# A change to a kernel

A Trainium2 kernel in Tile for eight cores. Each change is traced through the code before it is run; then its result is given, and at the end why.

## The inputs

From the reference program:

~~~python
D_MODEL = 2048
BATCH = 1
SEQ = 256
DEPTH = 1
N_HEADS = 8
HEAD_DIM = 128
ATTN_W = N_HEADS * HEAD_DIM
MOBA_BLOCK = 256
MOBA_TOPK = 3
Q_CHUNK = 64
POOL_WINDOWS = (2, 4, 8, 16)
POOL_GROUPS = len(POOL_WINDOWS)
POOL_W = 1024
POOL_GW = POOL_W // POOL_GROUPS
IN_W = 3 * ATTN_W + POOL_W
N_BRANCH = 2
D_FF = 5632
CONV_W = 3
ROPE_THETA = 10000.0
EPS = 1e-6
NEG = -1e30
kernel_name = "hybrid_moba_pool_convffn_block"
_drawn_inputs = setup_float32
def setup_float32(seed: int = 0) -> dict:
    key = jax.random.key(0)
    ks = jax.random.split(key, 20)
    nrm = lambda k, shape, s: jax.random.normal(k, shape, jnp.float32) * s
    L = DEPTH
    return {
        "x": nrm(ks[0], (BATCH, SEQ, D_MODEL), 1.0),
        "c": nrm(ks[1], (BATCH, D_MODEL), 1.0),
        "w_ada": nrm(ks[2], (L, D_MODEL, 6 * D_MODEL), 0.1 * D_MODEL ** -0.5),
        "b_ada": nrm(ks[3], (L, 6 * D_MODEL), 0.02),
        "norm_mix_g": 1.0 + nrm(ks[4], (L, D_MODEL), 0.02),
        "w_in": nrm(ks[5], (L, D_MODEL, IN_W), D_MODEL ** -0.5),
        "q_norm_g": 1.0 + nrm(ks[6], (L, HEAD_DIM), 0.02),
        "k_norm_g": 1.0 + nrm(ks[7], (L, HEAD_DIM), 0.02),
        "w_pool_grp": nrm(ks[8], (L, POOL_GROUPS, POOL_GW, POOL_GW), POOL_GW ** -0.5),
        "pool_scale": 1.0 + nrm(ks[9], (L, POOL_W), 0.02),
        "w_attn_br": nrm(ks[10], (L, ATTN_W, D_MODEL), ATTN_W ** -0.5),
        "w_pool_br": nrm(ks[11], (L, POOL_W, D_MODEL), POOL_W ** -0.5),
        "w_gate": nrm(ks[12], (L, D_MODEL, N_BRANCH * D_MODEL), D_MODEL ** -0.5),
        "b_gate": nrm(ks[13], (L, N_BRANCH * D_MODEL), 0.02),
        "w_o": nrm(ks[14], (L, D_MODEL, D_MODEL), D_MODEL ** -0.5),
        "norm_ffn_g": 1.0 + nrm(ks[15], (L, D_MODEL), 0.02),
        "w_up": nrm(ks[16], (L, D_MODEL, 2 * D_FF), D_MODEL ** -0.5),
        "conv_w": nrm(ks[17], (L, CONV_W, 2 * D_FF), CONV_W ** -0.5),
        "conv_b": nrm(ks[18], (L, 2 * D_FF), 0.02),
        "w_down": nrm(ks[19], (L, D_FF, D_MODEL), D_FF ** -0.5),
    }
def setup_float32(seed=0):
    import zlib
    import numpy as np
    out = dict(_drawn_inputs(seed))
    spreads = {}
    factors = {'b_ada': 3.54,
     'norm_mix_g': 8.0,
     'q_norm_g': 8.0,
     'k_norm_g': 8.0,
     'pool_scale': 28.126,
     'w_attn_br': 7.155,
     'w_gate': 4.617,
     'b_gate': 40.801,
     'norm_ffn_g': 24.214,
     'conv_b': 26.253}
    for name, (base, spread) in spreads.items():
        noise = np.random.default_rng([zlib.crc32(name.encode()), seed]).standard_normal(out[name].shape)
        drawn = base * np.exp(spread * noise) if base else spread * noise
        out[name] = __import__('jax').numpy.asarray(drawn.astype(out[name].dtype))
    for name, factor in factors.items():
        out[name] = (out[name] * factor).astype(out[name].dtype)
    return out
def setup_inputs():
    return {k: jnp.asarray(v).astype(jnp.bfloat16) for k, v in setup_float32(0).items()}
~~~

## The kernel

This version passes the check below.

~~~python
import numpy as np
import ml_dtypes
import concourse.bass as bass
from concourse.libnrt import PhysicalAddress
from concourse.replica_groups import get_dma_mask_from_physical, get_hbm_peer, logical_to_physical_core_id
from concourse import mybir
AX = ("core_a", "core_b", "hbm")
BF = mybir.dt.bfloat16
F32 = mybir.dt.float32
ACT = mybir.ActivationFunctionType
ALU = mybir.AluOpType
X = mybir.AxisListType.X
GROUPS = [list(range(8))]
EPS = 1e-6
D = 2048
def input_shard_spec():
    return {
        "w_in": (None, "hbm", None),
        "x": (None, None, AX),
        "norm_mix_g": (None, AX),
        "norm_ffn_g": (None, AX),
        "w_attn_br": (None, None, AX),
        "w_pool_br": (None, None, AX),
        "w_o": (None, None, AX),
        "w_down": (None, None, AX),
        "w_pool_grp": (None, ("core_a", "core_b"), None, "hbm"),
        "pool_scale": (None, AX),
    }
def _constants():
    s = np.arange(256)
    inv = 10000.0 ** (-np.arange(64, dtype=np.float32) / 64)
    ang = s.astype(np.float32)[:, None] * inv[None, :]
    rope = np.stack([np.cos(ang), np.sin(ang)], 1).astype(np.float32)
    rope = rope.reshape(2, 128, 2, 64).transpose(1, 0, 2, 3).reshape(128, 256)
    pools = []
    for w in (2, 4, 8, 16):
        m = np.zeros((128, 272), np.float32)
        for c in range(272):
            t, n = (c, w) if c < 256 else (c - 256, min(c - 255, w))
            m[max(0, t - w + 1):t + 1, c] = 1.0 / n
            if t < 128:
                m[t, c] -= 1.0
        pools.append(m)
    pools = np.stack(pools).astype(ml_dtypes.bfloat16)
    return np.ascontiguousarray(rope.astype(np.float16)), pools
def kernel(tc, ins, outs):
    nc = tc.nc
    PE, V, S, G, SP = nc.tensor, nc.vector, nc.scalar, nc.gpsimd, nc.sync
    rope_np, pool_np = _constants()
    rope_d = nc.inline_tensor(rope_np, name="rope_tab")
    pool_d = nc.inline_tensor(pool_np, name="pool_tab")
    pida = S.snap(S.partition_id())
    pidg = G.snap(G.partition_id())
    pidg2 = G.snap(pidg // 2)
    from contextlib import ExitStack
    with ExitStack() as es:
        wp = es.enter_context(tc.sbuf_pool(name="wp", bufs=1))
        cp = es.enter_context(tc.sbuf_pool(name="cp", bufs=1))
        gp = es.enter_context(tc.sbuf_pool(name="gp", bufs=1))
        tp = es.enter_context(tc.sbuf_pool(name="tp", bufs=3))
        ps = es.enter_context(tc.psum_pool(name="ps", bufs=1))
        es.enter_context(tc.manual_schedule())
        def bank(shape, dtype, name, tag="small"):
            return ps.tile(shape, dtype, name=name, tag=tag, bufs=4)
        def tmp(name, shape=(128, 256), dtype=F32):
            return tp.tile(list(shape), dtype, name=name, tag="t1k", bufs=13)
        stream = []
        window = 1000000
        def wait_for(d, earlier):
            tc.add_manual_dep(
                d.ins, earlier.ins.name,
                mybir.DependencyInfo(mybir.DependencyClass.Sync, mybir.DependencyReason.DATA),
                reason="order")
        def stream_dma(out, in_, window=window):
            d = SP.dma_start(out=out, in_=in_)
            size = int(np.prod(out.shape)) * 2
            cum = (stream[-1][1] if stream else 0) + size
            done = [i for i, c in stream if cum - c >= window]
            if done:
                tc.add_manual_dep(
                    d.ins, done[-1].ins.name,
                    mybir.DependencyInfo(mybir.DependencyClass.Sync, mybir.DependencyReason.DATA),
                    reason="pace")
            stream.append((d, cum))
            return d
        xrow = cp.tile([128, 2, 256], BF, name="xrow")
        S.dma_start(out=xrow[:], in_=ins["x"][0].rearrange("(t p) c -> p t c", p=128))
        va = cp.tile([30, 128], BF, name="va")
        S.dma_start(out=va[0:16, :], in_=ins["c"][0].rearrange("(k p) -> k p", p=128))
        wgrp = cp.tile([128, 2, 128], BF, name="wgrp")
        S.dma_start(out=wgrp[:], in_=ins["w_pool_grp"][0, 0].rearrange("(p k) d -> p k d", k=2))
        im = cp.tile([128, 256], BF, name="im")
        identb, maskb = im[:, 0:128], im[:, 128:256]
        G.memset(im[:], 0.0)
        G.affine_select(identb, identb, [[-1, 128]], ALU.not_equal, 1.0, 0, 1)
        G.affine_select(maskb, maskb, [[-1, 128]], ALU.is_ge, -1e30, 0, 1)
        bada = ins["b_ada"][0].rearrange("(f r j c) -> f r j c", f=6, r=8, j=2)
        for j in range(2):
            S.dma_start(out=va[16 + 6 * j:22 + 6 * j, :], in_=bada[:, bass.ds(pida, 1), j, :].rearrange("f r c -> (f r) c"))
        S.dma_start(out=va[28:30, :], in_=ins["norm_mix_g"][0].rearrange("(j c) -> j c", j=2))
        slots = dict(tag="w", bufs=11)
        ada = ins["w_ada"][0].rearrange("(k p) (f r c) -> p k f r c", p=128, f=6, r=8)
        win = ins["w_in"][0].rearrange("(k p) (f r c) -> p k f r c", p=128, f=4, r=4)
        wgt = ins["w_gate"][0].rearrange("(k p) (f r c) -> p k f r c", p=128, f=2, r=8)
        wup = ins["w_up"][0].rearrange("(k p) (f r c) -> p k f r c", p=128, f=2, r=8)
        def sl(v, k0, k1, f, who=None, c0=None, c1=None):
            return v[:, k0:k1, f, bass.ds(pid if who is None else who, 1), c0:c1].rearrange("p k r c -> p k (r c)")
        def wtile(name, shape):
            return wp.tile(shape, BF, name=name, **slots)
        ada1, w_in, w_u, w_gate, w_o, w_dn = [], [], [], [], [], []
        wpb = wp.tile([128, 8, 256], BF, name="wpb")
        wpbv = ins["w_pool_br"][0].rearrange("(k p) c -> p k c", p=128)
        stream_dma(wpb[:, 0:4, :], wpbv[:, 0:4, :])
        pid = SP.snap(SP.partition_id())
        pid2 = SP.snap(pid // 2)
        pidp = PE.snap(PE.partition_id())
        hb = PE.snap(pidp % 2)
        half4, own, oth = PE.snap(hb * 4), PE.snap(hb * 128), PE.snap(128 - hb * 128)
        for ch in range(4):
            t = wtile(f"ada1_{ch}", [128, 4, 2, 256])
            for f in range(2):
                stream_dma(t[:, :, f, :], sl(ada, 4 * ch, 4 * ch + 4, f))
            ada1.append(t)
        KORD = (0, 2, 4, 6, 1, 3, 5, 7)
        for ch in range(4):
            t = wtile(f"win_{ch}", [128, 2, 4, 256])
            for i in range(2):
                stream_dma(t[:, i, :, :], win[:, KORD[2 * ch + i], :, bass.ds(pid2, 1), :].rearrange("p f r c -> p f (r c)"))
            w_in.append(t)
        def load_halves(t, v, after=None, at=0):
            for q in range(2):
                d = stream_dma(t[:, 4 * q:4 * q + 4, :], v[:, 4 * q:4 * q + 4, :])
                if after is not None and q == at:
                    wait_for(d, after)
        def load_gate(f, h, qs, after=None):
            if qs[0] == 0:
                w_gate.append(wtile(f"wg_{f}{h}", [128, 8, 256]))
            for q in qs:
                d = stream_dma(w_gate[-1][:, 4 * q:4 * q + 4, :], sl(wgt, 8 * h + 4 * q, 8 * h + 4 * q + 4, f))
                if after is not None and q == qs[0]:
                    wait_for(d, after)
        load_gate(1, 0, (0, 1))
        load_gate(1, 1, (0,))
        wab = []
        ada2 = {}
        def load_ada2(f, h, after=None, at=0):
            t = wtile(f"ada2_{f}_{h}", [128, 8, 256])
            load_halves(t, sl(ada, 8 * h, 8 * h + 8, f), after, at)
            ada2.setdefault(f, []).append(t)
        def load_after_projection(after):
            load_gate(1, 1, (1,), after)
            for h in range(2):
                load_gate(0, h, (0, 1))
            stream_dma(wpb[:, 4:8, :], wpbv[:, 4:8, :])
            wab.append(wtile("wab", [128, 8, 256]))
            load_halves(wab[0], ins["w_attn_br"][0].rearrange("(k p) c -> p k c", p=128))
            for h in range(2):
                t = wtile(f"w_o{h}", [128, 8, 256])
                load_halves(t, ins["w_o"][0].rearrange("(k p) c -> p k c", p=128)[:, 8 * h:8 * h + 8, :])
                w_o.append(t)
            load_ada2(2, 0)
        r2b = [cp.tile([128, 258], F32, name=f"r2_{i}") for i in range(6)]
        identf = cp.tile([128, 128], F32, name="identf")
        V.tensor_copy(identf[:], identb)
        onesf = cp.tile([128, 128], F32, name="onesf")
        G.memset(onesf[:], 1.0)
        epsb = cp.tile([128, 1], F32, name="epsb")
        G.memset(epsb[:], EPS)
        mhalf = cp.tile([128, 4], F32, name="mhalf")
        G.memset(mhalf[:], -0.5)
        with tc.collective(replica_groups=GROUPS, sems=24, shared_outs=[]) as cc:
            sems = list(cc.sems)
            def exchange(dst, src, **pattern):
                sem = sems.pop(0)
                cc.shared_outs = [*cc.shared_outs, dst]
                n = cc.remote_dma_broadcast_einops(dst, src, remote_sem=sem, **pattern)
                cc.wait_inc(sem, n, acquire=[dst])
            def gather(dst, src):
                exchange(dst, src, repeat="R p f -> S p R f")
            def rstd_from(ssq, n, width, name):
                m = cp.tile([128, width], F32, name=name + "m")
                V.tensor_scalar(m[:], ssq, 1.0 / n, EPS, ALU.mult, ALU.add)
                r = cp.tile([128, width], F32, name=name)
                G.tensor_tensor(r[:], m[:], mhalf[:, 0:width], ALU.pow)
                return r
            xsq = tmp("xsq")
            ssx = cp.tile([128, 2], F32, name="ssx")
            for t in range(2):
                V.scalar_tensor_tensor(xsq[:], xrow[:, t, :], 1.0, xrow[:, t, :], ALU.mult, ALU.mult, accum_out=ssx[:, t:t + 1])
            ssxa = gp.tile([128, 8, 2], F32, name="ssxa")
            gather(ssxa[:], ssx[:])
            gqkr = cp.tile([1, 256], BF, name="gqkr")
            G.dma_start(out=gqkr[:, 0:128], in_=ins["q_norm_g"][:, :])
            G.dma_start(out=gqkr[:, 128:256], in_=ins["k_norm_g"][:, :])
            onesb = cp.tile([1, 128], BF, name="onesb")
            G.memset(onesb[:], 1.0)
            pt = bank([128, 30], BF, "pt")
            PE.transpose(pt[:], va[:], identb[0:30, 0:30])
            vaT = cp.tile([128, 30], F32, name="vaT")
            V.tensor_copy(vaT[:], pt[:])
            th = cp.tile([128, 16], F32, name="th")
            S.activation(th[:], vaT[:, 0:16], ACT.Tanh, scale=0.5)
            cs2 = cp.tile([128, 16], F32, name="cs2")
            V.scalar_tensor_tensor(cs2[:], th[:], 1.0, vaT[:, 0:16], ALU.add, ALU.mult)
            cs = cp.tile([128, 16], BF, name="cs")
            V.tensor_scalar(cs[:], cs2[:], 0.5, None, ALU.mult)
            ssxs = cp.tile([128, 2], F32, name="ssxs")
            V.tensor_reduce(ssxs[:], ssxa[:].rearrange("p r f -> p f r"), X, ALU.add)
            rx = rstd_from(ssxs[:], D, 2, "rx")
            xh = cp.tile([128, 2, 256], F32, name="xh", tag="c2k", bufs=6)
            for t in range(2):
                V.tensor_scalar(xh[:, t, :], xrow[:, t, :], rx[:, t:t + 1], None, ALU.mult)
            pm = bank([128, 16], F32, "pm")
            for k in range(12):
                for i in range(4):
                    f, j = divmod(i, 2)
                    PE.matmul(pm[:, i:i + 1], ada1[k // 4][:, k % 4, f, 128 * j:128 * j + 128], cs[:, k:k + 1],
                              start=(k == 0 and i == 0), stop=False, skip_group_check=True)
            phx = []
            for j in range(2):
                p = bank([128, 256], F32, "phx")
                for t in range(2):
                    PE.transpose(p[:, 128 * t:128 * t + 128], xh[:, t, 128 * j:128 * j + 128], identf[:])
                phx.append(p)
            for k in range(12, 16):
                for i in range(4):
                    f, j = divmod(i, 2)
                    PE.matmul(pm[:, i:i + 1], ada1[k // 4][:, k % 4, f, 128 * j:128 * j + 128], cs[:, k:k + 1],
                              start=False, stop=(k == 15), skip_group_check=True)
            mod = cp.tile([128, 6, 2], F32, name="mod")
            biasv = vaT[:, 16:28].rearrange("p (j f) -> p f j", j=2)
            V.tensor_tensor(mod[:, 0:2, :], pm[:, 0:4].rearrange("p (f j) -> p f j", j=2), biasv[:, 0:2, :], ALU.add)
            a1 = cp.tile([128, 2], F32, name="a1")
            V.scalar_tensor_tensor(a1[:], mod[:, 1, :], 1.0, vaT[:, 28:30], ALU.add, ALU.mult)
            def warm(n):
                p = bank([128, 256], F32, "warm", "acc")
                for _ in range(n):
                    PE.matmul(p[:], identb, im[:], start=True, stop=True)
            hT = []
            for j in range(2):
                hs = cp.tile([128, 256], BF, name=f"hs{j}")
                V.tensor_scalar(hs[:], phx[j][:], a1[:, j:j + 1], mod[:, 0, j:j + 1], ALU.mult, ALU.add)
                h = gp.tile([128, 8, 256], BF, name=f"hT{j}", tag=f"hT{j}", bufs=1)
                gather(h[:], hs[:])
                hT.append(h)
            gqk = bank([128, 2, 128], F32, "gqk")
            PE.matmul(gqk[:].rearrange("p q c -> p (q c)"), onesb[:], gqkr[:], start=True, stop=True)
            xT = cp.tile([128, 2, 256], F32, name="xT")
            pxt = bank([128, 2, 256], BF, "pxt")
            for j in range(2):
                for t in range(2):
                    PE.transpose(pxt[:, j, 128 * t:128 * t + 128], xrow[:, t, 128 * j:128 * j + 128], identb)
            S.copy(xT[:], pxt[:])
            warm(12)
            ropet = cp.tile([128, 2, 2, 64], mybir.dt.float16, name="ropet")
            G.dma_start(out=ropet[:], in_=rope_d[:, :].rearrange("p (t w c) -> p t w c", t=2, w=2))
            mpool = cp.tile([128, 272], BF, name="mpool")
            G.dma_start(out=mpool[:], in_=pool_d[bass.ds(pidg2, 1), :, :].rearrange("r p s -> p (r s)"))
            vb = cp.tile([7, 128], BF, name="vb")
            bg = ins["b_gate"][0].rearrange("(f r j c) -> f r j c", f=2, r=8, j=2)
            for j in range(2):
                G.dma_start(out=vb[2 * j:2 * j + 2, :], in_=bg[:, bass.ds(pidg, 1), j, :].rearrange("f r c -> (f r) c"))
            G.dma_start(out=vb[4:6, :], in_=ins["norm_ffn_g"][0].rearrange("(j c) -> j c", j=2))
            G.dma_start(out=vb[6:7, :], in_=ins["pool_scale"][:, :])
            def proj_psum(n, name, tag):
                return [bank([128, n], F32, f"{name}{t}", tag) for t in range(2)]
            p_oth, p_own, pu = proj_psum(384, "poth", "acc"), proj_psum(384, "pown", "acc"), proj_psum(256, "pu", "small")
            def proj(p, n, w3, i0, i1):
                for i in range(i0, i1):
                    R, j = divmod(KORD[i], 2)
                    for t in range(2):
                        lt = hT[j][:, bass.ds(half4 + R, 1), 128 * t:128 * t + 128].rearrange("p r s -> p (r s)")
                        PE.matmul(p[t][:].rearrange("p (f c) -> p f c", f=n), lt, w3(i), start=(i == 0), stop=(i == 7))
            def w_qkv(off):
                return lambda i: w_in[i // 2][:, i % 2, 0:3, bass.ds(off, 128)]
            for i0 in (0, 4):
                proj(p_oth, 3, w_qkv(oth), i0, i0 + 4)
                proj(p_own, 3, w_qkv(own), i0, i0 + 4)
            proj(pu, 1, lambda i: w_in[i // 2][:, i % 2, 3:4, :], 0, 8)
            def to_peer(dst, src):
                sem = sems.pop(0)
                cc.shared_outs = [*cc.shared_outs, dst]
                for arm in tc.SwitchCoreId([mybir.EngineType.Pool]):
                    nbr = get_hbm_peer(arm.pa)
                    cc.remote_dma(dst, src, remote_sem=sem, pid=nbr.peer_pid, routing_id=nbr.peer_routing_id,
                                  dma_engine_mask=nbr.peer_dma_mask)
                cc.wait_inc(sem, 16, acquire=[dst])
            sqk = cp.tile([128, 2, 256], F32, name="sqk", tag="c2k", bufs=6)
            S.copy(sqk[:, 0, :], p_oth[0][:, 0:256])
            sqkd = V.tensor_copy(sqk[:, 1, :], p_oth[1][:, 0:256])
            gqkp = gp.tile([128, 2, 256], F32, name="gqkp")
            to_peer(gqkp[:], sqk[:])
            load_after_projection(sqkd)
            CG = cp.tile([128, 2, 2, 128], F32, name="CG", tag="c2k", bufs=6)
            SG = cp.tile([128, 2, 2, 128], F32, name="SG", tag="c2k", bufs=6)
            for q in range(2):
                for hf in range(2):
                    a, b = slice(64 * hf, 64 * hf + 64), slice(64 - 64 * hf, 128 - 64 * hf)
                    V.tensor_tensor(CG[:, :, q, a], ropet[:, :, 0, :], gqk[:, q:q + 1, a].broadcast_to([128, 2, 64]), ALU.mult)
                    V.tensor_tensor(SG[:, :, q, a], ropet[:, :, 1, :], gqk[:, q:q + 1, b].broadcast_to([128, 2, 64]), ALU.mult)
            svu = cp.tile([128, 2, 384], BF, name="svu", tag="gt", bufs=2)
            for t in range(2):
                S.copy(svu[:, t, 0:128], p_oth[t][:, 256:384])
            ssq = cp.tile([128, 4], F32, name="ssq")
            vrow = cp.tile([128, 2, 128], BF, name="vrow")
            urow = cp.tile([128, 2, 256], BF, name="urow")
            qk = cp.tile([128, 2, 2, 128], F32, name="qk", tag="c2k", bufs=6)
            qraw = cp.tile([128, 2, 256], F32, name="qraw", tag="c2k", bufs=6)
            tab = cp.tile([128, 2], F32, name="tab")
            S.activation(tab[:, 0:1], epsb[:], ACT.Sqrt)
            vown = cp.tile([128, 2, 128], F32, name="vown")
            for t in range(2):
                S.copy(vown[:, t, :], p_own[t][:, 256:384])
            for t in range(2):
                V.tensor_tensor(qraw[:, t, :], p_own[t][:, 0:256], gqkp[:, t, :], ALU.add)
                for q in range(2):
                    S.activation(xsq[:, 0:128], qraw[:, t, 128 * q:128 * q + 128], ACT.Square, accum_out=ssq[:, 2 * t + q:2 * t + q + 1])
            rqkm = cp.tile([128, 4], F32, name="rqkm")
            S.activation(rqkm[:], ssq[:], ACT.Sqrt, bias=epsb[:], scale=1.0 / 128)
            for t in range(2):
                S.copy(svu[:, t, 128:384], pu[t][:])
            S.activation(tab[:, 1:2], epsb[:], ACT.Exp)
            for t in range(2):
                pq = qraw[:, t, :].rearrange("p (q h c) -> p q h c", q=2, h=2)
                ra = tmp("ra", (128, 2, 128))
                V.tensor_tensor(ra[:], qraw[:, t, :].rearrange("p (q c) -> p q c", q=2), CG[:, t, :, :], ALU.mult)
                rb = tmp("rb", (128, 2, 128))
                V.tensor_tensor(rb[:, :, 0:64], pq[:, :, 1, :], SG[:, t, :, 0:64], ALU.mult)
                V.tensor_tensor(rb[:, :, 64:128], pq[:, :, 0, :], SG[:, t, :, 64:128], ALU.mult)
                e = (G, V)[t]
                e.tensor_tensor(qk[:, t, :, 0:64], ra[:, :, 0:64], rb[:, :, 0:64], ALU.subtract)
                e.tensor_tensor(qk[:, t, :, 64:128], ra[:, :, 64:128], rb[:, :, 64:128], ALU.add)
            gvu = gp.tile([128, 2, 384], BF, name="gvu")
            to_peer(gvu[:], svu[:])
            vc = cp.tile([4, 2, 704], BF, name="vc")
            vcr = cp.tile([4, 2, 64], BF, name="vcr")
            cw = ins["conv_w"][0].rearrange("j (f r c) -> j f r c", f=2, r=8)
            cb = ins["conv_b"].rearrange("o (f r c) -> o f r c", f=2, r=8)
            for (v, c0, c1) in ((vc, 0, 704), (vcr, 0, 64)):
                G.dma_start(out=v[0:3, :, :], in_=cw[:, :, bass.ds(pidg, 1), c0:c1].rearrange("j f r c -> j f (r c)"))
                G.dma_start(out=v[3:4, :, :], in_=cb[:, :, bass.ds(pidg, 1), c0:c1].rearrange("o f r c -> o f (r c)"))
            rqk = cp.tile([128, 4], F32, name="rqk")
            V.reciprocal(rqk[:], rqkm[:])
            qs = cp.tile([128, 2], F32, name="qs")
            for t in (1, 0):
                V.tensor_scalar(qk[:, t, 1, :], qk[:, t, 1, :], rqk[:, 2 * t + 1:2 * t + 2], None, ALU.mult)
            for t in range(2):
                V.tensor_scalar(qs[:, t:t + 1], rqk[:, 2 * t:2 * t + 1], 128 ** -0.5, None, ALU.mult)
            pg = {}
            def gate(i, k0, k1):
                f, j = divmod(i, 2)
                if k0 == 0:
                    pg[i] = bank([128, 256], F32, "pg", "acc")
                for k in range(k0, k1):
                    R, jj = divmod(k, 2)
                    PE.matmul(pg[i][:], w_gate[2 * (1 - f) + k // 8][:, k % 8, 128 * j:128 * j + 128], hT[jj][:, R, :],
                              start=(k == 0), stop=(k == 15))
            gate(2, 0, 16)
            gate(3, 0, 2)
            pqk = bank([128, 2, 256], F32, "pqk")
            for q in range(2):
                for t in (1, 0):
                    PE.transpose(pqk[:, q, 128 * t:128 * t + 128], qk[:, t, q, :], identf[:])
            qkT = cp.tile([128, 2, 256], F32, name="qkT", tag="c2k", bufs=6)
            S.copy(qkT[:, 0, :], pqk[:, 0, :])
            V.tensor_copy(qkT[:, 1, :], pqk[:, 1, :])
            for t in range(2):
                V.tensor_tensor(urow[:, t, :], pu[t][:], gvu[:, t, 128:384], ALU.add)
            pvb = bank([128, 8], BF, "pvb")
            PE.transpose(pvb[:, 0:7], vb[:], identb[0:7, 0:7])
            vbT = cp.tile([128, 7], F32, name="vbT")
            S.copy(vbT[:], pvb[:, 0:7])
            hbg = cp.tile([128, 4], F32, name="hbg")
            S.mul(hbg[:], vbT[:, 0:4], 0.5)
            gate(3, 2, 12)
            pscr, prs = [], []
            for t in range(2):
                w = 128 * t + 128
                p = bank([128, 256], F32, "pscr")
                for kt in range(t + 1):
                    kb = slice(128 * kt, 128 * kt + 128)
                    PE.matmul(p[:, kb], qkT[:, 0, 128 * t:128 * t + 128], qkT[:, 1, kb], start=True, stop=(kt < t))
                PE.matmul(p[:, w - 128:w], identb, maskb, start=False, stop=True)
                pscr.append(p)
            pd = bank([128, 2, 256], F32, "pd")
            for h in range(2):
                u0, u1 = (urow[:, t, :].rearrange("p (c k) -> p k c", k=2)[:, h, :] for t in range(2))
                PE.matmul(pd[:, h, 0:16], u0, mpool[:, 256:272], start=True, stop=True)
                PE.matmul(pd[:, h, 16:128], u0, mpool[:, 16:128], start=True, stop=True)
                PE.matmul(pd[:, h, 128:256], u0, mpool[:, 128:256], start=True, stop=False)
                PE.matmul(pd[:, h, 128:256], u1, mpool[:, 0:128], start=False, stop=True)
            for t in range(2):
                w = 128 * t + 128
                mx = tp.tile([128, 1], F32, name="mx")
                V.tensor_reduce(mx[:], pscr[t][:, 0:w], X, ALU.max)
                nb = tp.tile([128, 1], F32, name="nb")
                V.tensor_scalar(nb[:], mx[:], qs[:, t:t + 1], -1.0, ALU.mult, ALU.mult)
                V.tensor_tensor(vrow[:, t, :], vown[:, t, :], gvu[:, t, 0:128], ALU.add)
                pr = tmp("pr")
                sm = tp.tile([128, 1], F32, name="sm")
                S.activation(pr[:, 0:w], pscr[t][:, 0:w], ACT.Exp, bias=nb[:], scale=qs[:, t:t + 1], accum_out=sm[:])
                prs.append((pr, sm))
            ds = cp.tile([128, 2, 256], BF, name="ds")
            S.copy(ds[:], pd[:])
            gt = [cp.tile([128, 2, 256], F32, name=f"gt{f}", tag="gt", bufs=2) for f in range(2)]
            def gate_tanh(i):
                f, j = divmod(i, 2)
                S.activation(gt[f][:, j, :], pg[i][:], ACT.Tanh, bias=hbg[:, 2 * j + f:2 * j + f + 1], scale=0.5)
            pmx = bank([128, 256], F32, "pmx")
            gate(3, 12, 16)
            gate(0, 0, 6)
            for kk in range(2):
                PE.matmul(pmx[:], wgrp[:, kk, :], ds[:, kk, :], start=(kk == 0), stop=(kk == 1))
            mxs = cp.tile([128, 256], BF, name="mxs")
            pbs = []
            for t in range(2):
                w = 128 * t + 128
                pr, sm = prs[t]
                rs = tp.tile([128, 1], F32, name="rs")
                V.reciprocal(rs[:], sm[:])
                pb = tmp("pb", (128, 256), BF)
                V.tensor_scalar(pb[:, 0:w], pr[:, 0:w], rs[:], None, ALU.mult)
                pbs.append(pb)
            V.tensor_scalar(mxs[:], pmx[:], vbT[:, 6:7], None, ALU.mult)
            mx8 = gp.tile([128, 8, 256], BF, name="mx8", tag="mx8", bufs=1)
            gather(mx8[:], mxs[:])
            gate_tanh(2)
            gate_tanh(3)
            gate(0, 6, 12)
            PT = cp.tile([128, 2, 256], BF, name="PT")
            ppt = bank([128, 2, 256], BF, "ppt")
            for t in range(2):
                for kt in range(t + 1):
                    PE.transpose(ppt[:, kt, 128 * t:128 * t + 128], pbs[t][:, 128 * kt:128 * kt + 128], identb)
            V.tensor_copy(PT[:, 0, :], ppt[:, 0, :])
            V.tensor_copy(PT[:, 1, 128:256], ppt[:, 1, 128:256])
            gate(0, 12, 16)
            gate(1, 0, 2)
            pav = bank([128, 256], F32, "pav")
            PE.matmul(pav[:, 0:128], vrow[:, 0, :], PT[:, 0, 0:128], start=True, stop=True)
            PE.matmul(pav[:, 128:256], vrow[:, 0, :], PT[:, 0, 128:256], start=True, stop=False)
            PE.matmul(pav[:, 128:256], vrow[:, 1, :], PT[:, 1, 128:256], start=False, stop=True)
            as_ = cp.tile([128, 256], BF, name="as_")
            asd = S.copy(as_[:], pav[:])
            aT = gp.tile([128, 8, 256], BF, name="aT", tag="aT", bufs=1)
            gather(aT[:], as_[:])
            load_ada2(2, 1, asd)
            for h in range(2):
                load_ada2(4, h)
            gate_tanh(0)
            gate(1, 2, 16)
            gate_tanh(1)
            m2s = []
            for j in range(2):
                pyp = bank([128, 256], F32, "pyp")
                for k in range(8):
                    PE.matmul(pyp[:], wpb[:, k, 128 * j:128 * j + 128], mx8[:, k, :], start=(k == 0), stop=(k == 7))
                m2 = tmp("m2")
                V.scalar_tensor_tensor(m2[:], gt[1][:, j, :], 1.0, pyp[:], ALU.add, ALU.mult)
                m2s.append(m2)
            mT = []
            for j in range(2):
                pya = bank([128, 256], F32, "pya")
                for k in range(8):
                    PE.matmul(pya[:], wab[0][:, k, 128 * j:128 * j + 128], aT[:, k, :], start=(k == 0), stop=(k == 7))
                m1 = tmp("m1")
                V.scalar_tensor_tensor(m1[:], gt[0][:, j, :], 1.0, pya[:], ALU.add, ALU.mult)
                ms = cp.tile([128, 256], BF, name=f"ms{j}")
                msd = V.tensor_tensor(ms[:], m1[:], m2s[j][:], ALU.add)
                m = gp.tile([128, 8, 256], BF, name=f"mT{j}", tag=f"mT{j}", bufs=1)
                gather(m[:], ms[:])
                mT.append(m)
            for h in range(2):
                load_ada2(3, h, msd if h == 0 else None)
            pvc = bank([128, 11, 4], F32, "pvc")
            for ti in range(11):
                lt = vc[:, ti // 5, 64 + 128 * (ti % 5):192 + 128 * (ti % 5)] if ti < 10 else vcr[:].rearrange("p f c -> p (f c)")
                PE.matmul(pvc[:, ti, :], lt, identb[0:4, 0:4], start=True, stop=True)
            cwT = cp.tile([128, 11, 4], F32, name="cwT")
            S.copy(cwT[:], pvc[:])
            nws = cp.tile([128, 11], F32, name="nws")
            V.tensor_tensor(nws[:], cwT[:, :, 2], cwT[:, :, 1], ALU.add)
            V.scalar_tensor_tensor(nws[:], nws[:], -1.0, cwT[:, :, 0], ALU.mult, ALU.subtract)
            pm2 = bank([128, 1, 2], F32, "pm2")
            pm3r = bank([128, 2, 2], F32, "pm3r")
            def mod2(f):
                for j in range(2):
                    for k in range(16):
                        PE.matmul((pm2 if f == 2 else pm3r)[:, 0 if f == 2 else f - 3, j:j + 1], ada2[f][k // 8][:, k % 8, 128 * j:128 * j + 128], cs[:, k:k + 1],
                                  start=(k == 0), stop=(k == 15))
            mod2(2)
            warm(9)
            mod2(4)
            po = [bank([128, 256], F32, "po", "acc") for _ in range(2)]
            for jj in range(2):
                for j in range(2):
                    for R in range(8):
                        k = 2 * R + jj
                        PE.matmul(po[j][:], w_o[k // 8][:, k % 8, 128 * j:128 * j + 128], mT[jj][:, R, :],
                                  start=(jj == 0 and R == 0), stop=(jj == 1 and R == 7))
            a2 = cp.tile([128, 2], F32, name="a2")
            V.tensor_tensor(mod[:, 4, :], pm3r[:, 1, :], biasv[:, 4, :], ALU.add)
            V.scalar_tensor_tensor(a2[:], mod[:, 4, :], 1.0, vbT[:, 4:6], ALU.add, ALU.mult)
            V.tensor_tensor(mod[:, 2, :], pm2[:, 0, :], biasv[:, 2, :], ALU.add)
            g1h = cp.tile([128, 2], F32, name="g1h")
            V.tensor_scalar(g1h[:], mod[:, 2, :], 0.5, None, ALU.mult)
            xs = [cp.tile([128, 256 + 4 * j], BF, name=f"xs{j}") for j in range(2)]
            xa = [gp.tile([128, 8, 258 + 2 * j], BF, name=f"xa{j}") for j in range(2)]
            xsd = []
            x1T = cp.tile([128, 2, 256], F32, name="x1T")
            sq1 = cp.tile([128, 2, 256], F32, name="sq1", tag="c2k", bufs=6)
            for j in range(2):
                V.scalar_tensor_tensor(x1T[:, j, :], po[j][:], g1h[:, j:j + 1], xT[:, j, :], ALU.mult, ALU.add)
                S.square(sq1[:, j, :], x1T[:, j, :])
                xsd.append(V.tensor_scalar(xs[j][:, 0:256], x1T[:, j, :], a2[:, j:j + 1], None, ALU.mult))
                if j == 0:
                    gather(xa[0][:, :, 0:256], xs[0][:])
            mod2(3)
            V.tensor_tensor(mod[:, 3, :], pm3r[:, 0, :], biasv[:, 3, :], ALU.add)
            for j in range(2):
                shd = V.tensor_copy(xs[1][:, 258 - 2 * j:260 - 2 * j], mod[:, 3, j:j + 1].broadcast_to([128, 2]))
            gather(xa[1][:], xs[1][:])
            V.tensor_copy(xa[0][:, :, 256:258], xa[1][:, :, 258:260])
            w_up0, w_up1 = [], []
            for (lst, c0, c1) in ((w_up0, 0, 320), (w_up1, 320, 704)):
                for ch in range(4):
                    t = wp.tile([128, 4, 2, c1 - c0], BF, name=f"wup{c0}_{ch}")
                    for f in range(2):
                        d = stream_dma(t[:, :, f, :], sl(wup, 4 * ch, 4 * ch + 4, f, None, c0, c1))
                        if c0 == 0 and ch == 1 and f == 0:
                            wait_for(d, shd)
                    lst.append(t)
            wdv = ins["w_down"][0].rearrange("(r q) c -> q r c", r=8)
            w_dr = wp.tile([128, 4, 256], BF, name="w_dr")
            def load_dn(c):
                t = wtile(f"wdn_{c}", [128, 8, 256])
                for q in range(2):
                    stream_dma(t[:, 4 * q:4 * q + 4, :], wdv[64 + 128 * c:192 + 128 * c, 4 * q:4 * q + 4, :], *((3000000,) if c == 4 else ()))
                w_dn.append(t)
            load_dn(0)
            load_dn(1)
            wdr = ins["w_down"][0].rearrange("(a b q) c -> b q a c", a=4, b=2)
            for b in range(2):
                stream_dma(w_dr[64 * b:64 * b + 64, :, :], wdr[b, 0:64, :, :])
            for h in range(2):
                load_ada2(5, h)
            for c in range(2, 5):
                load_dn(c)
            og = []
            for t in range(2):
                ogt = gp.tile([128, 8, 256], BF, name=f"og{t}")
                og.append(ogt)
            pss = bank([128, 2], F32, "pss")
            for t in range(2):
                for j in range(2):
                    PE.matmul(pss[:, t:t + 1], sq1[:, j, 128 * t:128 * t + 128], onesf[:, 0:1], start=(j == 0), stop=(j == 1))
            ss1 = cp.tile([128, 2], F32, name="ss1")
            S.copy(ss1[:], pss[:])
            ss1a = gp.tile([128, 8, 2], F32, name="ss1a")
            gather(ss1a[:], ss1[:])
            wl = cp.tile([128, 16, 2, 64], BF, name="wl", tag="wl", bufs=1)
            S.copy(wl[:, 0:4, :, :], w_up0[0][:, :, :, 0:64])
            V.tensor_copy(wl[:, 4:8, :, :], w_up0[1][:, :, :, 0:64])
            ss1s = cp.tile([128, 2], F32, name="ss1s")
            V.tensor_reduce(ss1s[:], ss1a[:].rearrange("p r f -> p f r"), X, ALU.add)
            r1 = rstd_from(ss1s[:], D, 2, "r1")
            px1 = bank([128, 2, 256], F32, "px1")
            for t in range(2):
                for j in range(2):
                    PE.transpose(px1[:, t, 128 * j:128 * j + 128], x1T[:, j, 128 * t:128 * t + 128], identf[:])
            warm(5)
            x1r = cp.tile([128, 2, 256], F32, name="x1r")
            S.copy(x1r[:], px1[:])
            dgs = []
            for t in range(2):
                dg = tmp("dg", (128, 128))
                V.tensor_scalar(dg[:], identf[:], r1[:, t:t + 1], None, ALU.mult)
                dgs.append(dg)
            for ch in range(2, 4):
                G.tensor_copy(wl[:, 4 * ch:4 * ch + 4, :, :], w_up0[ch][:, :, :, 0:64])
            pup = {}
            def lhs_up(ti, k):
                if ti == 10:
                    return wl[:, k, :, :].rearrange("p f c -> p (f c)")
                f, c = divmod(ti, 5)
                if c < 2:
                    return w_up0[k // 4][:, k % 4, f, 64 + 128 * c:192 + 128 * c]
                return w_up1[k // 4][:, k % 4, f, 128 * (c - 2):128 * (c - 2) + 128]
            def up_mm(ti, R, jj, first, last, n=258):
                PE.matmul(pup[ti][:, 0:n], lhs_up(ti, 2 * R + jj), xa[jj][:, R, 0:n], start=first, stop=last, skip_group_check=True)
            conv, pre = {}, {}
            def up_read(ti):
                p = pup[ti]
                r2 = r2b[len(pre) % 6]
                V.tensor_scalar(r2[:, 0:2], p[:, 256:258], -1.0, None, ALU.mult)
                V.tensor_tensor(r2[:, 2:258], p[:, 0:256], rb1[:], ALU.mult)
                kc = tp.tile([128, 1], F32, name="kc", bufs=8)
                V.scalar_tensor_tensor(kc[:], r2[:, 0:1], nws[:, ti:ti + 1], cwT[:, ti, 3:4], ALU.mult, ALU.add)
                c0 = tmp("c0")
                S.activation(c0[:], r2[:, 2:258], ACT.Identity, bias=kc[:], scale=cwT[:, ti, 2:3])
                pre[ti] = (r2, c0)
            mid = {}
            def up_conv_a(ti):
                r2, c0 = pre[ti]
                a1 = tmp("a1")
                S.activation(a1[:], r2[:, 1:257], ACT.Copy, scale=cwT[:, ti, 1:2])
                c1 = tmp("c1")
                G.tensor_tensor(c1[:], c0[:], a1[:], ALU.add)
                mid[ti] = c1
            def up_conv_b(ti):
                c2 = tmp("c2")
                V.scalar_tensor_tensor(c2[:], pre[ti][0][:, 0:256], cwT[:, ti, 0:1], mid[ti][:], ALU.mult, ALU.add)
                conv[ti] = c2
            def up_conv(ti):
                r2, c0 = pre[ti]
                c1 = tmp("c1")
                V.scalar_tensor_tensor(c1[:], r2[:, 1:257], cwT[:, ti, 1:2], c0[:], ALU.mult, ALU.add)
                c2 = tmp("c2")
                V.scalar_tensor_tensor(c2[:], r2[:, 0:256], cwT[:, ti, 0:1], c1[:], ALU.mult, ALU.add)
                conv[ti] = c2
            hid = {}
            tanhs = {}
            def glu_tanh(c):
                n = 128 if c < 5 else 64
                a = conv[c if c < 5 else 10][0:n, :]
                t = tmp("tg")
                S.activation(t[0:n, :], a, ACT.Tanh, scale=0.5)
                tanhs[c] = t
            ugs = {}
            def glu_u(c):
                n = 128 if c < 5 else 64
                a = conv[c if c < 5 else 10][0:n, :]
                u = tmp("ug")
                V.scalar_tensor_tensor(u[0:n, :], tanhs[c][0:n, :], 1.0, a, ALU.add, ALU.mult)
                ugs[c] = u
            def glu(c):
                n = 128 if c < 5 else 64
                if c < 5:
                    b = conv[5 + c][:]
                else:
                    cb2 = tmp("cb2", (64, 256))
                    V.tensor_copy(cb2[:], conv[10][64:128, :])
                    b = cb2[:]
                hs = cp.tile([n, 256], BF, name=f"hid{c}")
                V.tensor_tensor(hs[:], ugs[c][0:n, :], b, ALU.mult)
                hg = gp.tile([n, 8, 256], BF, name=f"hidg{c}", tag=("hT0", "hT1", "mx8", "aT", "mT0", "mT1")[c], bufs=1)
                if c == 4:
                    for t in range(2):
                        gather(hg[:, :, 128 * t:128 * t + 128], hs[:, 128 * t:128 * t + 128])
                else:
                    gather(hg[:], hs[:])
                hid[c] = hg
            group0 = [0, 5, 1, 6, 10]
            by_f = [0, 1, 5, 6, 10]
            for ti in by_f:
                pup[ti] = bank([128, 258], F32, "pup", "acc" if ti < 10 else "small")
                for R in range(2):
                    up_mm(ti, R, 0, R == 0, False, 256)
            for ti in by_f:
                for R in range(2):
                    PE.matmul(pup[ti][:, 256:258], lhs_up(ti, 2 * R), xa[1][:, R, 258:260], start=False, stop=False, skip_group_check=True)
                for R in range(2):
                    up_mm(ti, R, 1, False, False)
            for R0 in (2,):
                for ti in by_f:
                    for R in (R0, R0 + 1):
                        for jj in range(2):
                            up_mm(ti, R, jj, False, False)
            prb = bank([128, 256], F32, "prb")
            for t in range(2):
                PE.matmul(prb[:, 128 * t:128 * t + 128], onesf[:], dgs[t][:], start=True, stop=True)
            rb1 = cp.tile([128, 256], F32, name="rb1")
            S.copy(rb1[:], prb[:])
            for ti in group0:
                for R in range(4, 8):
                    for jj in range(2):
                        up_mm(ti, R, jj, False, R == 7 and jj == 1)
            up_read(0)
            up_read(5)
            up_conv(0)
            up_conv_a(5)
            glu_tanh(0)
            up_read(1)
            glu_u(0)
            up_conv_b(5)
            glu(0)
            up_read(6)
            up_conv(1)
            up_conv_a(6)
            glu_tanh(1)
            up_read(10)
            glu_u(1)
            up_conv_b(6)
            glu(1)
            up_conv(10)
            glu_tanh(5)
            glu_u(5)
            glu(5)
            def pair(ts, tag):
                for R in range(8):
                    for ti in ts:
                        if R == 0:
                            pup[ti] = bank([128, 258], F32, "pup", tag)
                        for jj in range(2):
                            up_mm(ti, R, jj, R == 0 and jj == 0, R == 7 and jj == 1)
            pair((2, 7, 3, 8), "acc")
            pair((4, 9), "small")
            up_read(2)
            up_read(7)
            h5 = cp.tile([128, 4, 256], BF, name="h5", tag="c2k", bufs=6)
            hv = hid[5][:].rearrange("p (a b) f -> p a b f", b=2)
            for c in (2, 3, 4):
                up_conv_a(5 + c)
                up_conv(c)
                glu_tanh(c)
                if c < 4:
                    up_read(c + 1)
                    S.copy(h5[64 * (c - 2):64 * (c - 1), :, :], hv[:, :, c - 2, :])
                glu_u(c)
                up_conv_b(5 + c)
                glu(c)
                if c < 4:
                    up_read(c + 6)
            def to_root(dst, src):
                sem = sems.pop(0)
                cc.shared_outs = [*cc.shared_outs, dst]
                for arm in tc.SwitchCoreId([mybir.EngineType.Pool]):
                    if arm.logical % 8:
                        cc.remote_dma_broadcast_einops(dst, src, remote_sem=sem, repeat="R p f -> S p R f")
                cc.wait_inc(sem, 14, acquire=[dst])
            pd = [bank([128, 256], F32, "pdn", "acc") for _ in range(2)]
            def down(t, c, first=False, last=False):
                ts = slice(128 * t, 128 * t + 128)
                if c == 5:
                    for a in range(4):
                        PE.matmul(pd[t][:], h5[:, a, ts], w_dr[:, a, :], start=False, stop=False)
                    return
                for R in range(8):
                    PE.matmul(pd[t][:], hid[c][:, R, ts], w_dn[c][:, R, :], start=first and R == 0, stop=last and R == 7)
            for t in range(2):
                down(t, 0, first=True)
                down(t, 1)
            pm3 = bank([128, 2], F32, "pm3")
            for j in range(2):
                for k in range(16):
                    PE.matmul(pm3[:, j:j + 1], ada2[5][k // 8][:, k % 8, 128 * j:128 * j + 128], cs[:, k:k + 1], start=(k == 0), stop=(k == 15))
            for c in (5, 2):
                for t in range(2):
                    down(t, c)
            V.tensor_tensor(mod[:, 5, :], pm3[:], biasv[:, 5, :], ALU.add)
            pg2 = bank([128, 256], F32, "pg2")
            g2r = cp.tile([128, 256], F32, name="g2r")
            dg2s = []
            for j in range(2):
                dg2 = tmp("dg2", (128, 128))
                V.tensor_scalar(dg2[:], identf[:], mod[:, 5, j:j + 1], 0.5, ALU.mult, ALU.mult)
                dg2s.append(dg2)
            for j in range(2):
                PE.matmul(pg2[:, 128 * j:128 * j + 128], onesf[:], dg2s[j][:], start=True, stop=True)
            S.copy(g2r[:], pg2[:])
            for t in range(2):
                down(t, 3)
            for t in range(2):
                down(t, 4, last=True)
                y = tmp("y")
                V.tensor_tensor(y[:], pd[t][:], g2r[:], ALU.mult)
                ogt = og[t]
                ob = cp.tile([128, 256], BF, name=f"ob{t}")
                V.tensor_tensor(ob[:], y[:], x1r[:, t, :], ALU.add)
                S.copy(ogt[:, 0, :], ob[:])
                for h in range(2):
                    rows = slice(64 * h, 64 * h + 64)
                    to_root(ogt[rows], ob[rows])
                    SP.dma_start(out=outs[0][0, 128 * t + 64 * h:128 * t + 64 * h + 64, :], in_=ogt[rows].rearrange("p r f -> p (r f)"))
~~~

## The check

Each version is built for the chip and then run in the instruction-level simulator with its race detector on. The run must end, and the outputs must be finite and agree with the reference within bounds. A version can fail by a data race, a semaphore race, a deadlock, NaN or inf, wrong values, a read of memory that it has not written, or a refusal by the build. The simulator fills memory that was never written with NaN and refuses most reads of bytes that still belong to an earlier tile. Tile gives a tile its slot at its first write; tiles of one tag take their slots in the order in which the code first writes them, while other ready work may be reordered; a deadlock over slots is found when the kernel is built. The race detector takes semaphore waits and drains, with what follows from them, as order. Queue order serves between TensorE's matmuls and transposes, except in the row-tile case below; on another engine it does not order a compute instruction's write after an earlier compute instruction's read, whatever the distance. It also counts as data races, when nothing orders them, two engines on one PSUM bank and 32-partition quadrant, reads included; two matmuls from different row tiles of one tiling mode into one bank and quadrant; and two Pool instructions in which different Q7 cores both read or both write the same 16 partitions, the cores being counted from each operand's start partition. A wait on an engine's compute instruction covers its earlier compute instructions. Most reads of SBUF or PSUM bytes last written under another tensor's name are refused, padding included.

## Change 1, to the kernel above

~~~diff
--- before.py
+++ after.py
@@ -549,6 +549,8 @@
             og = []
             for t in range(2):
                 ogt = gp.tile([128, 8, 256], BF, name=f"og{t}")
+                if t:
+                    G.memset(ogt[:], 0.0)
                 og.append(ogt)
             pss = bank([128, 2], F32, "pss")
             for t in range(2):
@@ -721,13 +723,6 @@
                 glu(c)
                 if c < 4:
                     up_read(c + 6)
-            def to_root(dst, src):
-                sem = sems.pop(0)
-                cc.shared_outs = [*cc.shared_outs, dst]
-                for arm in tc.SwitchCoreId([mybir.EngineType.Pool]):
-                    if arm.logical % 8:
-                        cc.remote_dma_broadcast_einops(dst, src, remote_sem=sem, repeat="R p f -> S p R f")
-                cc.wait_inc(sem, 14, acquire=[dst])
             pd = [bank([128, 256], F32, "pdn", "acc") for _ in range(2)]
             def down(t, c, first=False, last=False):
                 ts = slice(128 * t, 128 * t + 128)
@@ -764,11 +759,14 @@
                 down(t, 4, last=True)
                 y = tmp("y")
                 V.tensor_tensor(y[:], pd[t][:], g2r[:], ALU.mult)
-                ogt = og[t]
-                ob = cp.tile([128, 256], BF, name=f"ob{t}")
-                V.tensor_tensor(ob[:], y[:], x1r[:, t, :], ALU.add)
-                S.copy(ogt[:, 0, :], ob[:])
-                for h in range(2):
-                    rows = slice(64 * h, 64 * h + 64)
-                    to_root(ogt[rows], ob[rows])
-                    SP.dma_start(out=outs[0][0, 128 * t + 64 * h:128 * t + 64 * h + 64, :], in_=ogt[rows].rearrange("p r f -> p (r f)"))
+                V.tensor_tensor(og[t][:, 0, :], y[:], x1r[:, t, :], ALU.add)
+            pieces = [(t, slice(64 * h, 64 * h + 64)) for t in range(2) for h in range(2)]
+            recv = [sems.pop(0) for _ in pieces]
+            cc.shared_outs = [*cc.shared_outs, *(og[t][rows] for t, rows in pieces)]
+            for arm in tc.SwitchCoreId([mybir.EngineType.Pool, mybir.EngineType.SP]):
+                for sem, (t, rows) in zip(recv, pieces):
+                    if arm.logical % 8:
+                        cc.remote_dma_broadcast_einops(og[t][rows], og[t][rows, 0, :], remote_sem=sem, repeat="R p f -> S p R f")
+                    else:
+                        cc.wait_inc(sem, 14, acquire=[og[t][rows]])
+                        SP.dma_start(out=outs[0][0, 128 * t + rows.start:128 * t + rows.stop, :], in_=og[t][rows].rearrange("p r f -> p (r f)"))
~~~

### Trace

1. Hunks in order.
 - Hunk 1: in the `og` loop, `if t: G.memset(ogt[:], 0.0)` adds one Pool write over all 128x8x256 bf16 of `og1`; `og0` gets none.
 - Hunk 2: deletes `to_root`, with its Pool-only `SwitchCoreId`, one semaphore per call and `cc.wait_inc(sem, 14, ...)` on every core.
 - Hunk 3: drops `ob0`, `ob1` and the ScalarE copy. VectorE writes `og[t][:, 0, :]` directly. Four pieces (t, rows 0-63 or 64-127) take four semaphores. One switch over Pool and SP makes seven cores send and core 0 wait 14 and store.

2. Semaphore supply. The pops are: `ssxa` 1, `hT` 2 (3), `gqkp` (4), `gvu` (5), `mx8` (6), `aT` (7), `mT` 2 (9), `xa` 2 (11), `ss1a` (12), `hid` 0, 1, 5, 2, 3 (17), `hid4` in two halves (19). `recv` takes four, making 23 of `sems=24`. The pop is outside the arm loop, so all arms share the same four. The count equals the old one.

3. Does 14 still fit? Senders are the arms with `arm.logical % 8` nonzero, ranks 1 to 7. The old code waited 14 with the same seven senders, which gives 2 per sender. Each piece has its own semaphore, so increments of two pieces cannot mix. On core 0, piece 0 waits on `recv[0]` until all seven have landed, and only then stores rows 0-63. The last piece uses `recv[3]` for rows 64-127 of `og1` and stores to output rows 128+64 to 128+128. The wait is reachable only when everything has arrived.

4. Does a send overwrite its own source? The source is `og[t][rows, 0, :]`, bytes 0-511 of each partition's 4096. With `"R p f -> S p R f"` rank r writes block r of the destination, so rank 1 writes bytes 512-1023 and rank 7 writes 3584-4095. Block 0 would be written only by rank 0, which does not send. Source and remote destinations are disjoint in bytes on every core, the sender's own copy included. Shapes: the source is [64, 256], matching `p f`; the destination is [64, 8, 256], matching `p R f`.

5. Who writes what core 0 stores? Block 0 comes from `V.tensor_tensor(og[t][:, 0, :], ...)`, under the name `og0` or `og1`. Blocks 1-7 come from the seven senders. The store reads all eight after the VectorE dependency and `acquire=[og[t][rows]]`. Every byte is written under the tile's own name before the read; `og0` needs no memset for that. The odd condition `if t` leaves no unwritten byte in `og0`.

6. Can a fast peer's block land in `og1` before this core's memset, and then be wiped or race with it? The memset is on Pool, ahead of the later Pool work: `r1` by `G.tensor_tensor`, the `wl` copies, and `c1` in `up_conv_a(5)`. VectorE waits for `c1` in `up_conv_b(5)`, and a wait on an engine's compute instruction covers its earlier compute instructions. `glu(0)` then makes `hs`, whose gather goes to every core. A peer sends `og1` only after `down(1, 0)` has read `hid[0]`, which waited for all cores' parts, this one included. The chain memset, `c1`, `c2`, `hid0`, peer's down product, peer's send is complete for every sender.

7. The local second write to `og1` is VectorE on block 0 after the Pool memset of the same bytes. It is a write-after-write across engines, and Tile emits the semaphore. Operands: the memset is a bf16 SBUF write on Pool, legal; the VectorE add reads `y` and `x1r`, float32 SBUF starting at partition 0, and writes bf16 SBUF, legal. The memset and neighbouring Pool instructions start at partition 0, so each Q7 core keeps its own 16 partitions.

8. `og0` without a memset: peers may write blocks 1-7 before VectorE writes block 0 here. Its name is its own tag with one buffer, as the many simultaneously live named tiles of these pools require, so no other tile holds those bytes. Remote and local writes are in different blocks. No access conflicts.

9. Removed waits: cores 1-7 no longer wait for the blocks they receive. Is any local access on them left unordered? They read only block 0 for the sends; nothing reads blocks 1-7 there, and the memset is ordered by step 6. For the semaphores, no wait on those cores can meet the unobserved increments, since each of the four is used once. Whether leaving the collective clears the semaphores, and with what barrier, is not printed; this remains the open risk.

10. Unwritten output on cores 1-7: the store is now only in core 0's arm. In the passing code a non-root core put its own slice into column block 0, which is rank 0's place, so its output was already wrong there unless it happened to match. The check therefore can only rest on core 0's output.

11. Deadlock: core 0's SP waits for seven senders. The senders wait on their own VectorE writes, and core 0 has already sent its `hid` parts before the switch. No sender waits on core 0's store. Both engines used in the arms, Pool and SP, are listed in the switch. The Trainium skill's demand for a full completion count before a dependent DMA is met by the 14.

12. Space: two `cp` tiles of 512 bytes per partition vanish and nothing is added.

13. Weighing. The riskiest new access is the memset of `og1` against peers' writes; it is closed by `G.tensor_tensor(c1[:], c0[:], a1[:], ALU.add)` feeding the `hid0` gather that each sender needs. The source inside the destination tile is closed by rank 0 not sending. The only remaining doubt is the unobserved increments on cores 1-7 at the collective's end, which would show as a semaphore race. No printed line makes it fail, so the forecast is a pass.

Verdict before the run: it passes the check (chance of passing: 66 in 100).

### Result

The version failed with a semaphore race.

~~~text
concourse.bass_interp.WorkerRaceCondition: Worker process crashed during simulation: 2 (exit code 1), 3 (exit code 1), 4 (exit code 1), 5 (exit code 1), 6 (exit code 1), 7 (exit code 1), 8 (exit code 1)
Worker 2 raised bass_rust.SemaphoreRace: SP (I-18974) waits for semaphore $120 collective_19_88 >= 14, which counts Pool (I-5859) (incremented it to 16), but core 1 (I-2545), which incremented it to 2, is not ordered after it: on hardware it may land before the wait and be what the wait sees instead.
(The other workers' errors are in this exception's `raised`, and on stderr.)
~~~

## Trying a fix

On worker 2 an SP wait for $120 `collective_19_88` >= 14 counts a Pool increment (I-5859) to 16, while core 1's (I-2545) to 2 is not ordered after that wait. Only core 0's arm announces 14, under the `else:` that change 1 added. The join pads every other arm by 14, so there the count is 2 from the core's own send plus 14 of padding, 16. The wait that closes the kernel can pass on the padding with the remote increments still in flight. All seven senders reach every core, so each core really gains 7 * 2 = 14. Step 9 held those increments to meet no wait. A repair can announce 14 in every arm, leaving nothing to pad. A wait only after the join would come behind core 0's store, which needs it inside the arm.

~~~diff
--- before.py
+++ after.py
@@ -768,5 +768,5 @@
                     if arm.logical % 8:
                         cc.remote_dma_broadcast_einops(og[t][rows], og[t][rows, 0, :], remote_sem=sem, repeat="R p f -> S p R f")
-                    else:
-                        cc.wait_inc(sem, 14, acquire=[og[t][rows]])
+                    cc.wait_inc(sem, 14, acquire=[og[t][rows]])
+                    if arm.logical % 8 == 0:
                         SP.dma_start(out=outs[0][0, 128 * t + rows.start:128 * t + rows.stop, :], in_=og[t][rows].rearrange("p r f -> p (r f)"))
~~~

Every arm now announces 14 on each of the four semaphores, so the join adds nothing and the closing wait counts exactly the seven senders' increments. Core 0 keeps wait, then store. The new risk is a sender's next piece reading the same `og` tile after an acquire: even if it waited for the previous piece, every sender has issued that piece first, so no cycle arises. Semaphores stay at 23 of 24 and space is unchanged. A data race in the shared source tile remains possible but unlikely. Chance of passing: 84 in 100.

The patched version passed the check.

The pass confirms that 14 announced in every arm leaves no padding for a wait to count. The patched version was not run on a chip. It cures the fault: only the real increments now meet the closing wait. Given up is the change's dropping of `cc.wait_inc` on cores 1 to 7; the single switch, the in-place sends and the store on core 0 alone stay. That worker 2 is core 1, as "the core's own send" takes it, is likely, not printed. No other printed switch announces unequal counts.

## Why change 1 failed

The rule that decides is the tools' own: arms of one switch may announce different totals on a slot, the join pads the smaller ones up to the largest, and every announced count is waited for at the end of the kernel. Before the change, `to_root` called `cc.wait_inc(sem, 14, acquire=[dst])` after its arm loop, on every core, so no arm was padded.

As far as the printed code shows, cores 1 to 7 read only block 0 of `og`, which is their own, and core 0's store waits for its exact 14.

The trace in hindsight. Step 9 went wrong: "no wait on those cores can meet the unobserved increments, since each of the four is used once." It assumed that a core without a `wait_inc` in its arm has no wait on the slot. The diff shows `wait_inc` in one branch and the sends in the other, on the same `recv` slots, so the announced totals could be compared arm by arm before the run.

Step 9 did name the leftover increments at the collective's end as the open risk, and step 13 named a semaphore race as its form, but step 13 then set that aside.

Step 3's wait, "reachable only when everything has arrived", and step 11's SP waiting for seven senders hold on core 0, but say nothing of the other seven. As called here, `cc.wait_inc` itself holds no engine; SP waits on core 0 because the store it issues reads the `acquire` buffer.

To carry over. When `cc.wait_inc` moves into one arm of a core switch, compare for each arm the count announced on every slot with the increments that really reach that core. An arm that receives pushes but announces less than another arm gets padded, and pad and pushes can then meet the same wait.
